# A change to a kernel

A Trainium2 kernel in Tile for eight cores. Each change is traced through the code before it is run; then its result is given, and at the end why.

## The inputs

From the reference program:

~~~python
D_MODEL = 2048
BATCH = 1
SEQ = 512
DEPTH = 1
PLE_DIM = 256
CHUNK = 128
SGU_GROUPS = 8
SGU_GROUP_DIM = 128
SGU_WIDTH = SGU_GROUPS * SGU_GROUP_DIM
SB_HEADS = 8
SB_HEAD_DIM = 128
SB_WIDTH = SB_HEADS * SB_HEAD_DIM
Q_BLOCK = 128
FFN_HIDDEN = ((8 * D_MODEL + 3 * 256 - 1) // (3 * 256)) * 256
EPS = 1e-6
IN_COLS = 2 * SGU_WIDTH + 3 * SB_WIDTH + 2 * D_MODEL
kernel_name = "hybrid_sgu_stickbreaking_block"
_drawn_inputs = setup_float32
def setup_float32(seed: int = 0) -> dict:
    key = jax.random.key(0)
    ks = jax.random.split(key, 20)
    f = jnp.float32
    def nrm(k, shape, fan_in):
        return jax.random.normal(k, shape, f) * (fan_in ** -0.5)
    def gain(k, shape):
        return 1.0 + 0.05 * jax.random.normal(k, shape, f)
    return {
        "x": jax.random.normal(ks[0], (BATCH, SEQ, D_MODEL), f),
        "p": jax.random.normal(ks[1], (DEPTH, BATCH, SEQ, PLE_DIM), f),
        "attn_norm_g": gain(ks[2], (DEPTH, D_MODEL)),
        "w_in": nrm(ks[3], (DEPTH, D_MODEL, IN_COLS), D_MODEL),
        "sgu_norm_g": gain(ks[4], (DEPTH, SGU_GROUPS, SGU_GROUP_DIM)),
        "w_s": nrm(ks[5], (DEPTH, SGU_GROUPS, CHUNK, CHUNK), CHUNK),
        "b_s": 1.0 + 0.1 * jax.random.normal(ks[6], (DEPTH, SGU_GROUPS, CHUNK), f),
        "q_norm_g": gain(ks[7], (DEPTH, SB_HEAD_DIM)),
        "k_norm_g": gain(ks[8], (DEPTH, SB_HEAD_DIM)),
        "w_up_a": nrm(ks[9], (DEPTH, SGU_WIDTH, D_MODEL), SGU_WIDTH),
        "w_up_b": nrm(ks[10], (DEPTH, SB_WIDTH, D_MODEL), SB_WIDTH),
        "w_o": nrm(ks[11], (DEPTH, D_MODEL, D_MODEL), D_MODEL),
        "ffn_norm_g": gain(ks[12], (DEPTH, D_MODEL)),
        "w_ffn_in": nrm(ks[13], (DEPTH, D_MODEL, 2 * FFN_HIDDEN), D_MODEL),
        "w_ffn_out": nrm(ks[14], (DEPTH, FFN_HIDDEN, D_MODEL), FFN_HIDDEN),
        "ple_norm_g": gain(ks[15], (DEPTH, D_MODEL)),
        "w_ple_gate": nrm(ks[16], (DEPTH, D_MODEL, D_MODEL), D_MODEL),
        "w_ple": nrm(ks[17], (DEPTH, PLE_DIM, D_MODEL), PLE_DIM),
    }
def setup_float32(seed=0):
    import zlib
    import numpy as np
    out = dict(_drawn_inputs(seed))
    spreads = {}
    factors = {'sgu_norm_g': 5.143, 'q_norm_g': 7.316, 'k_norm_g': 7.445, 'ple_norm_g': 22.925}
    for name, (base, spread) in spreads.items():
        noise = np.random.default_rng([zlib.crc32(name.encode()), seed]).standard_normal(out[name].shape)
        drawn = base * np.exp(spread * noise) if base else spread * noise
        out[name] = __import__('jax').numpy.asarray(drawn.astype(out[name].dtype))
    for name, factor in factors.items():
        out[name] = (out[name] * factor).astype(out[name].dtype)
    return out
def setup_inputs():
    return {k: jnp.asarray(v).astype(jnp.bfloat16) for k, v in setup_float32(0).items()}
~~~

## The kernel

This version passes the check below.

~~~python
from concourse import bass, mybir
import concourse.tile as tile
BF = mybir.dt.bfloat16
F32 = mybir.dt.float32
AF = mybir.ActivationFunctionType
OP = mybir.AluOpType
GROUPS = [list(range(8))]
ALL = ("core_a", "core_b", "hbm")
EPS = 1e-6
D = 2048
KT = 16
FF = 5632
FL = 704
CH = 256
DEPTH = 4
NB = 6
def input_shard_spec():
    return {
        "w_s": (None, ALL, None, None),
        "b_s": (None, ALL, None),
        "sgu_norm_g": (None, ALL, None),
        "w_up_a": (None, None, ALL),
        "w_up_b": (None, None, ALL),
        "w_o": (None, None, ALL),
        "w_ffn_out": (None, ALL, None),
    }
def kernel(tc, ins, outs):
    nc = tc.nc
    out = outs[0]
    x = ins["x"][0]
    w_in = ins["w_in"][0]
    w_ff = ins["w_ffn_in"][0]
    sp_pid = nc.sync.partition_id()
    ve_pid = nc.vector.partition_id()
    ac_pid = nc.scalar.partition_id()
    from contextlib import ExitStack
    with ExitStack() as es:
        cp = es.enter_context(tc.tile_pool(name="cst", bufs=1))
        wp = es.enter_context(tc.tile_pool(name="wts", bufs=1))
        a8 = es.enter_context(tc.tile_pool(name="a8", bufs=4))
        a4 = es.enter_context(tc.tile_pool(name="a4", bufs=10))
        kp = es.enter_context(tc.tile_pool(name="keep", bufs=1))
        sp = es.enter_context(tc.tile_pool(name="work", bufs=2))
        pm = es.enter_context(tc.tile_pool(name="pm", bufs=NB, space=bass.MemoryType.PSUM))
        pt = es.enter_context(tc.tile_pool(name="pt", bufs=2, space=bass.MemoryType.PSUM))
        def big8(name, shape=None, dt=BF):
            return a8.tile(shape or [128, 4128], dt, name=name, tag="a8")
        def big4(name):
            return a4.tile([128, 2048], BF, name=name, tag="a4")
        def bank(name, dt=F32):
            return pm.tile([128, 512 if dt == F32 else 1024], dt, name=name, tag="pm")
        def tbank(name):
            return pt.tile([128, 1024], BF, name=name, tag="pt")
        ident = cp.tile([128, 128], BF, name="ident")
        ident2 = cp.tile([128, 128], BF, name="ident2")
        identf = cp.tile([128, 128], F32, name="identf")
        tri = cp.tile([128, 128], BF, name="tri")
        nones = cp.tile([128, 128], BF, name="nones")
        onesf = cp.tile([128, 128], F32, name="onesf")
        onec = cp.tile([128, 2], BF, name="onec")
        mask = cp.tile([128, 2, 256], BF, name="mask")
        mhalf = cp.tile([128, 6], F32, name="mhalf")
        for t, v in ((ident, 1.0), (ident2, 2.0), (identf, 1.0)):
            nc.gpsimd.memset(t[:], 0.0)
            nc.gpsimd.affine_select(out=t[:], in_=t[:], compare_op=OP.not_equal, fill=v, base=0,
                                    pattern=[[-1, 128]], channel_multiplier=1)
        nc.gpsimd.memset(mhalf[:], -0.5)
        nc.gpsimd.memset(tri[:], -1.0)
        nc.gpsimd.affine_select(out=tri[:], in_=tri[:], compare_op=OP.is_gt, fill=0.0, base=0,
                                pattern=[[-1, 128]], channel_multiplier=1)
        nc.vector.memset(nones[:], -1.0)
        nc.vector.memset(onesf[:], 1.0)
        nc.vector.memset(onec[:], 1.0)
        nc.gpsimd.memset(mask[:], 1.0)
        nc.gpsimd.affine_select(out=mask[:, 0, :], in_=mask[:, 0, :], compare_op=OP.is_gt, fill=0.0, base=0,
                                pattern=[[1, 256]], channel_multiplier=-1)
        nc.gpsimd.affine_select(out=mask[:, 1, :], in_=mask[:, 1, :], compare_op=OP.is_gt, fill=0.0, base=-128,
                                pattern=[[1, 256]], channel_multiplier=-1)
        gr = cp.tile([64, 128], BF, name="gr")
        grA = cp.tile([16, 128], BF, name="grA")
        nc.vector.memset(gr[:], 0.0)
        nc.scalar.dma_start(out=grA[:], in_=ins["attn_norm_g"][0].rearrange("(k p) -> k p", p=128))
        ws = cp.tile([128, 128], BF, name="ws")
        bB = cp.tile([128, 128], BF, name="bB")
        xt = {}
        loads = []
        ev = {}
        ld = {"t": 2.0, "depth": DEPTH}
        def load(o, i_, nm=None, mb=1.0, half=False):
            b = nc.sync.dma_start(out=o, in_=i_)
            n_ = ld["depth"]
            if len(loads) >= n_:
                tc.add_manual_dep(b.ins, loads[-n_].ins.name,
                                  mybir.DependencyInfo(mybir.DependencyClass.Sync, mybir.DependencyReason.DATA),
                                  reason="bounded loads in flight")
            loads.append(b)
            ld["t"] += mb * (6.2 if half else 3.1)
            if nm:
                ev[nm] = ld["t"] + 1.0
        def load_x(t):
            xt[t] = big4(f"xt{t}")
            load(xt[t][:], x[128 * t:128 * t + 128, :], f"x{t}", 0.5)
        wn = wp.tile([128, KT, 512], BF, name="wn", tag="wA", bufs=1)
        wu = wp.tile([128, KT, 128], BF, name="wu", tag="wu", bufs=1)
        wg = wp.tile([128, KT, 512], BF, name="wg", tag="wB", bufs=1)
        wua, wub = big4("wua"), big4("wub")
        wos = [big4("wo0"), big4("wo1")]
        wo3 = [t[:].rearrange("p (k c) -> p k c", k=8) for t in wos]
        wf = [wp.tile([128, 2, 2 * FL], BF, name=f"wf{i}", tag="wf", bufs=8) for i in range(8)]
        def rows(ap, k0, k1):
            return ap[128 * k0:128 * k1].rearrange("(k p) c -> p k c", p=128)
        wfd = ins["w_ffn_out"][0]
        def load_wg(h):
            for g in range(2):
                load(wg[:, 8 * g:8 * g + 8, 256 * h:256 * h + 256],
                     rows(w_in[:, bass.ds(sp_pid * 256 + 5120 + 2048 * h, 256)], 8 * g, 8 * g + 8), f"wg{h}{g}", 0.5)
        load_x(0)
        load_x(1)
        load_wg(0)
        load_x(2)
        load_x(3)
        for i, nm in enumerate(("ffn_norm_g", "ple_norm_g")):
            nc.sync.dma_start(out=gr[16 * i:16 * i + 16, :], in_=ins[nm][0].rearrange("(k p) -> k p", p=128))
        for i, nm in enumerate(("sgu_norm_g", "q_norm_g", "k_norm_g")):
            nc.sync.dma_start(out=gr[32 + i:33 + i, :], in_=ins[nm][0:1, :] if i else ins[nm][0])
        nc.sync.dma_start(out=ws[:], in_=ins["w_s"][0, 0])
        nc.sync.dma_start(out=bB[:], in_=ins["b_s"][0, 0].partition_broadcast(128))
        load_wg(1)
        for s in range(4):
            for q in range(4):
                load(wn[:, 4 * s:4 * s + 4, 128 * q:128 * q + 128],
                     rows(w_in[:, bass.ds(sp_pid * 128 + 1024 * (q + 1), 128)], 4 * s, 4 * s + 4), f"wn{s}", 0.125, True)
        for h in range(2):
            load(wu[:, 8 * h:8 * h + 8, :], rows(w_in[:, bass.ds(sp_pid * 128, 128)], 8 * h, 8 * h + 8), "wu", 0.25, True)
        xo = cp.tile([128, 4, 256], BF, name="xo")
        for i, w_ in enumerate((wua, wub)):
            load(w_[:].rearrange("p (k c) -> p k c", k=8), rows(ins[("w_up_a", "w_up_b")[i]][0], 0, 8), f"wup{i}", 0.5)
        for h in range(2):
            load(wo3[h], rows(ins["w_o"][0], 8 * h, 8 * h + 8), "wo", 0.5)
        load(xo[:], rows(x[:, bass.ds(sp_pid * 256, 256)], 0, 4), "xo", 0.25)
        for i in range(8):
            load(wf[i][:, :, 0:FL], rows(w_ff[:, bass.ds(sp_pid * FL, FL)], 2 * i, 2 * i + 2), None, 0.35)
            load(wf[i][:, :, FL + 64:2 * FL],
                 rows(w_ff[:, bass.ds(sp_pid * FL + FF, 640)], 2 * i, 2 * i + 2), None, 0.32)
            load(wf[i][:, :, FL:FL + 64],
                 rows(w_ff[:, bass.ds(sp_pid * FL + (FF + 640), 64)], 2 * i, 2 * i + 2), f"wf{i}", 0.07)
        nc.scalar.preload_act_table_set("gelu_apprx_tanh_and_others")
        pg = tbank("pg")
        nc.tensor.transpose(pg[:, 0:16], grA[:], ident[0:16, 0:16])
        gA = cp.tile([128, 16], F32, name="gA")
        nc.vector.tensor_copy(gA[:], pg[:, 0:16])
        gT = cp.tile([128, 64], F32, name="gT")
        gF, gP, gS = gT[:, 0:16], gT[:, 16:32], gT[:, 32:33]
        gqk = cp.tile([128, 1], F32, name="gqk")
        gFo = cp.tile([128, 2], F32, name="gFo")
        wsT = cp.tile([128, 128], BF, name="wsT")
        kT = kp.tile([128, 512], BF, name="kT")
        vA = kp.tile([128, 4, 128], BF, name="vA")
        def rsqrt(ss, n, scale, eps, nm):
            ms = sp.tile([128, n], F32, name="ms_" + nm, tag="ms")
            nc.vector.tensor_scalar(ms[:], ss, scale, eps, OP.mult, OP.add)
            r = sp.tile([128, n], F32, name="r_" + nm, tag="rs", bufs=4)
            nc.gpsimd.tensor_tensor(r[:], ms[:], mhalf[:, 0:n], OP.pow)
            return r
        st = {}
        clk = [0.0]
        free = [NB]
        act_set = ["gelu_apprx_tanh_and_others"]
        lock = []
        def mm(o, l, r, n, start, stop, **kw):
            nc.tensor.matmul(o, l, r, start=start, stop=stop, **kw)
            clk[0] += n * 0.000512
        def tr(o, i_, idn, cost=0.107):
            nc.tensor.transpose(o, i_, idn)
            clk[0] += cost
        def post(nm, lat=0.0):
            ev[nm] = clk[0] + lat
        def acq(n=1):
            while free[0] < n:
                yield lambda: free[0] >= n
            free[0] -= n
        def rel(n=1):
            free[0] += n
        SETS = {AF.Gelu_apprx_tanh: ("gelu_apprx_tanh_and_others",), AF.Exp: ("natural_log_exp_and_others",),
                AF.Ln: ("natural_log_exp_and_others",), AF.Silu: ("silu_and_others",),
                AF.Tanh: ("gelu_apprx_tanh_and_others", "silu_and_others")}
        def tact(o, i_, f, **kw):
            if act_set[0] not in SETS[f]:
                act_set[0] = SETS[f][-1 if "attn1" in ev else 0]
                nc.scalar.preload_act_table_set(act_set[0])
            nc.scalar.activation(o, i_, f, **kw)
        def unlocked():
            while lock:
                yield lambda: not lock
        def when(c):
            if c is None:
                return 0.0
            if isinstance(c, str):
                return ev.get(c)
            if callable(c):
                return 0.0 if c() else None
            return c
        def run(gens):
            live = [[g, None] for g in gens]
            while live:
                best, soon = None, None
                for e in live:
                    w = when(e[1])
                    if w is None:
                        continue
                    if w <= clk[0]:
                        best = e
                        break
                    if soon is None or w < soon:
                        soon = w
                if best is None:
                    assert soon is not None, "nothing can run"
                    clk[0] = soon
                    continue
                try:
                    best[1] = next(best[0])
                except StopIteration:
                    live.remove(best)
        def exchange(dst, src, sem_tag, **pat):
            with tc.collective(replica_groups=GROUPS, shared_outs=[dst], sems=1, stream=sem_tag) as cc:
                inc = cc.remote_dma_broadcast_einops(dst, src, remote_sem=cc.sems[0], **pat)
                cc.wait_inc(cc.sems[0], inc, acquire=[dst])
        def g_x(t):
            c, tt = t // 2, t % 2
            yield f"x{t}"
            if tt == 0:
                st["h", c] = big8(f"hT{c}")[:, 0:4096].rearrange("p (k t) -> p k t", k=KT)
            h3 = st["h", c]
            xx = xt[t]
            s1 = sp.tile([128, 1], F32, name=f"s1{t}", tag="s1")
            s2 = sp.tile([128, 2], F32, name=f"s2{t}", tag="s2")
            jk = [sp.tile([128, 1024], BF, name=f"jk{t}{h}", tag="f512", bufs=4) for h in range(2)]
            nc.scalar.activation(jk[0][:], xx[:, 0:1024], AF.Square, accum_out=s2[:, 0:1])
            if t == 0:
                nc.vector.scalar_tensor_tensor(jk[1][:], xx[:, 1024:2048], 1.0, xx[:, 1024:2048],
                                               OP.mult, OP.mult, accum_out=s2[:, 1:2])
            else:
                nc.scalar.activation(jk[1][:], xx[:, 1024:2048], AF.Square, accum_out=s2[:, 1:2])
                yield clk[0] + 2.5
            nc.vector.tensor_add(s1[:], s2[:, 0:1], s2[:, 1:2])
            r = rsqrt(s1[:], 1, 1.0 / D, EPS, f"x{t}")
            nc.vector.tensor_scalar(xx[:], xx[:], r[:, 0:1], None, OP.mult)
            yield clk[0] + (3.5 if t == 0 else 2.0)
            for g in range(2):
                pb = tbank(f"px{t}{g}")
                p3 = pb[:].rearrange("p (k t) -> p k t", k=8)
                for k in range(8):
                    kk = 8 * g + k
                    tr(p3[:, k, :], xx[:, 128 * kk:128 * kk + 128], ident[:])
                if g and t in (0, 2):
                    for k in range(8):
                        nc.scalar.mul(h3[:, 8 + k, 128 * tt:128 * tt + 128], p3[:, k, :], gA[:, 8 + k:9 + k])
                else:
                    nc.vector.tensor_tensor(h3[:, 8 * g:8 * g + 8, 128 * tt:128 * tt + 128], p3,
                                            gA[:, 8 * g:8 * g + 8].unsqueeze(2).to_broadcast([128, 8, 128]), OP.mult)
                if g == 0:
                    yield None
            post(f"h{t}", 1.3)
        def g_ws():
            yield ev["x3"] + 3.0
            pw = tbank("pw")
            nc.tensor.transpose(pw[:, 0:128], ws[:], ident[:])
            nc.tensor.transpose(pw[:, 128:192], gr[:], ident[0:64, 0:64])
            nc.vector.tensor_copy(gT[:], pw[:, 128:192])
            nc.vector.scalar_tensor_tensor(gqk[:], gT[:, 33:34], 128.0 ** -0.5, gT[:, 34:35], OP.mult, OP.mult)
            nc.vector.tensor_scalar(gFo[:], gF[:, bass.ds(ve_pid * 2, 2)], 0.5, None, OP.mult)
            nc.vector.tensor_copy(wsT[:], pw[:, 0:128])
            nc.gpsimd.affine_select(out=wsT[:], in_=wsT[:], compare_op=OP.is_ge, fill=0.0, base=0,
                                    pattern=[[1, 128]], channel_multiplier=-1)
        def g_nat(c):
            yield f"h{2 * c}"
            yield f"h{2 * c + 1}"
            yield "wn0"
            yield from acq(2)
            h3 = st["h", c]
            pss = [bank(f"pn{2 * c + tt}") for tt in range(2)]
            for s in range(4):
                yield f"wn{s}"
                for tt in range(2):
                    for k in range(4 * s, 4 * s + 4):
                        mm(pss[tt][:], h3[:, k, 128 * tt:128 * tt + 128], wn[:, k, :], 512, k == 0, k == KT - 1)
                    yield None
            qT = sp.tile([128, 256], BF, name=f"qT{c}", tag="k2", bufs=6)
            st["qT", c] = qT
            vns, qk = [], []
            yield from unlocked()
            s6 = sp.tile([128, 2, 3], F32, name=f"s6{c}", tag="s3")
            vgs = []
            for tt in range(2):
                t = 2 * c + tt
                ps = pss[tt]
                vg = sp.tile([128, 128], F32, name=f"vg{t}", tag="f256", bufs=4)
                jq = sp.tile([128, 128], BF, name=f"jq{t}", tag="jq")
                jv = sp.tile([128, 128], BF, name=f"jv{t}", tag="jv")
                tact(vg[:], ps[:, 0:128], AF.Gelu_apprx_tanh)
                nc.scalar.activation(jq[:], ps[:, 128:256], AF.Square, accum_out=s6[:, tt, 1:2])
                nc.scalar.activation(jq[:], ps[:, 256:384], AF.Square, accum_out=s6[:, tt, 2:3])
                nc.vector.scalar_tensor_tensor(jv[:], vg[:], 1.0, vg[:], OP.mult, OP.mult, accum_out=s6[:, tt, 0:1])
                nc.scalar.copy(vA[:, t, :], ps[:, 384:512])
                vgs.append(vg)
            r = rsqrt(s6[:].rearrange("p a b -> p (a b)"), 6, 1.0 / 128, EPS, f"n{c}")
            yield clk[0] + 3.0
            for tt in range(2):
                t = 2 * c + tt
                qkn = sp.tile([128, 2, 128], BF, name=f"qkn{t}", tag="qn")
                nc.vector.tensor_tensor(qkn[:], pss[tt][:, 128:384].rearrange("p (a b) -> p a b", a=2),
                                        r[:, 3 * tt + 1:3 * tt + 3].unsqueeze(2).to_broadcast([128, 2, 128]), OP.mult)
                qk.append((qkn[:, 0, :], qkn[:, 1, :]))
            for tt in range(2):
                vn = sp.tile([128, 128], BF, name=f"vn{2 * c + tt}", tag="vn")
                nc.vector.tensor_scalar(vn[:], vgs[tt][:], r[:, 3 * tt:3 * tt + 1], None, OP.mult)
                vns.append(vn)
            rel(2)
            st["vn", c] = vns
            post(f"vn{c}", 1.8)
            yield clk[0] + 1.2
            for tt in range(2):
                t = 2 * c + tt
                pb = tbank(f"pq{t}")
                tr(pb[:, 0:128], qk[tt][0], ident[:])
                tr(pb[:, 128:256], qk[tt][1], ident[:])
                nc.vector.tensor_scalar(qT[:, 128 * tt:128 * tt + 128], pb[:, 0:128], gqk[:, 0:1], None, OP.mult)
                nc.scalar.copy(kT[:, 128 * t:128 * t + 128], pb[:, 128:256])
            post(f"qk{c}", 0.7)
        def g_u(c):
            yield f"h{2 * c}"
            yield f"h{2 * c + 1}"
            yield "wu"
            yield from acq(1)
            h3 = st["h", c]
            ps = bank(f"pu{c}")
            for k in range(KT):
                mm(ps[:, 0:256], wu[:, k, :], h3[:, k, :], 256, k == 0, k == KT - 1)
                if k == 7:
                    yield None
            yield from unlocked()
            uT = sp.tile([128, 256], F32, name=f"uT{c}", tag="f256", bufs=4)
            tact(uT[:], ps[:, 0:256], AF.Gelu_apprx_tanh)
            yield f"vn{c}"
            ya = sp.tile([128, 256], BF, name=f"ya{c}", tag="k2", bufs=6)
            for tt in range(2):
                sl = slice(128 * tt, 128 * tt + 128)
                sl2 = slice(256 + 128 * tt, 256 + 128 * tt + 128)
                mm(ps[:, sl2], st["vn", c][tt][:], wsT[:], 128, True, True)
                m1 = sp.tile([128, 128], F32, name=f"mx{c}{tt}", tag="dg")
                nc.vector.scalar_tensor_tensor(m1[:], ps[:, sl2], gS, bB[:], OP.mult, OP.add)
                nc.vector.tensor_tensor(ya[:, sl], m1[:], uT[:, sl], OP.mult)
            rel(1)
            yaT = big4(f"yaT{c}")
            st["yaT", c] = yaT
            exchange(yaT[:].rearrange("p (r t) -> p r t", r=8), ya[:], f"a{c}", repeat="R p t -> S p R t")
            post(f"ya{c}", 6.0)
        def g_g(c, i):
            early = c == 0 and i == 0
            yield f"h{2 * c}"
            if not early:
                yield f"h{2 * c + 1}"
            yield f"wg{i}0"
            if ("tg", c) not in st:
                st["tg", c] = kp.tile([128, 4, 256], BF, name=f"tg{c}", tag="tg", bufs=2)
            tg = st["tg", c]
            h3 = st["h", c]
            yield from acq(1)
            ps = bank(f"pgg{c}{i}")
            p3 = ps[:].rearrange("p (a t) -> p a t", a=2)
            for t0, t1 in (((0, 128), (128, 256)) if early else ((0, 256),)):
                if t0:
                    yield f"h{2 * c + 1}"
                for a in range(2):
                    m = 2 * i + a
                    for k in range(KT):
                        if k == 8:
                            yield f"wg{i}1"
                        mm(p3[:, a, t0:t1], wg[:, k, 128 * m:128 * m + 128], h3[:, k, t0:t1], t1 - t0,
                           k == 0, k == KT - 1)
                    yield None
            yield from unlocked()
            tact(tg[:, 2 * i:2 * i + 2, :], p3, AF.Tanh, scale=0.5)
            rel(1)
            post(f"tg{c}{i}", 1.0)
        def g_attn(c):
            for cc_ in range(c + 1):
                yield f"qk{cc_}"
            yield from acq(c + 3)
            yield from unlocked()
            lock.append(c)
            qT = st["qT", c]
            order = list(reversed(range(c + 1)))
            sps, lbs, pzs, azs = {}, {}, {}, {}
            for p in order:
                pzs[p] = bank(f"pz{c}{p}")
                for j in range(2):
                    kb = 2 * p + j
                    mm(pzs[p][:, 256 * j:256 * j + 256], kT[:, 128 * kb:128 * kb + 128], qT[:], 256, True, True)
            for p in order:
                azs[p] = sp.tile([128, 512], F32, name=f"az{c}{p}", tag="f512", bufs=4)
                nc.scalar.activation(azs[p][:], pzs[p][:], AF.Abs)
                tact(azs[p][:], azs[p][:], AF.Exp, scale=-1.0)
                tact(azs[p][:], azs[p][:], AF.Ln, bias=1.0)
            yield clk[0] + 2.6
            for p in order:
                s_ = sp.tile([128, 512], BF, name=f"sp{c}{p}", tag="k1", bufs=8)
                nc.vector.scalar_tensor_tensor(s_[:], pzs[p][:], 0.0, azs[p][:], OP.max, OP.add)
                if p == c:
                    nc.vector.tensor_tensor(s_[:], s_[:], mask[:].rearrange("p a t -> p (a t)"), OP.mult)
                lb = sp.tile([128, 512], F32, name=f"lb{c}{p}", tag="f512", bufs=4)
                nc.vector.scalar_tensor_tensor(lb[:], pzs[p][:], 0.0, azs[p][:], OP.min, OP.subtract)
                sps[p] = s_
                lbs[p] = lb
            yield clk[0] + 1.6
            po = bank(f"po{c}")
            nkb = 2 * (c + 1)
            ws_ = {}
            for p in order:
                pc = bank(f"pc{c}{p}")
                for j in range(2):
                    kb = 2 * p + j
                    o = pc[:, 256 * j:256 * j + 256]
                    rest = list(range(kb + 1, nkb))
                    mm(o, tri[:], sps[p][:, 256 * j:256 * j + 256], 256, True, len(rest) == 0)
                    for n, kk in enumerate(rest):
                        mm(o, nones[:], sps[kk // 2][:, 256 * (kk % 2):256 * (kk % 2) + 256], 256,
                           False, n == len(rest) - 1)
                lb = lbs[p]
                nc.vector.tensor_tensor(lb[:], pc[:], lb[:], OP.add)
                w_ = sp.tile([128, 512], BF, name=f"w{c}{p}", tag="k1", bufs=8)
                tact(w_[:], lb[:], AF.Exp)
                if p == c:
                    nc.vector.tensor_tensor(w_[:], w_[:], mask[:].rearrange("p a t -> p (a t)"), OP.mult)
                ws_[p] = w_
                if p:
                    yield clk[0] + 0.8
            lock.clear()
            post(f"attn{c}")
            yield clk[0] + 2.0
            for p in order:
                for j in range(2):
                    kb = 2 * p + j
                    mm(po[:, 0:256], vA[:, kb, :], ws_[p][:, 256 * j:256 * j + 256], 256,
                       p == c and j == 0, p == 0 and j == 1)
            yb = sp.tile([128, 256], BF, name=f"yb{c}", tag="k2", bufs=6)
            nc.vector.tensor_copy(yb[:], po[:, 0:256])
            rel(c + 3)
            ybT = big4(f"ybT{c}")
            st["ybT", c] = ybT
            exchange(ybT[:].rearrange("p (r t) -> p r t", r=8), yb[:], f"b{c}", repeat="R p t -> S p R t")
            post(f"yb{c}", 5.0)
        def g_s3(c):
            yield f"ya{c}"
            yield "wup0"
            yield from acq(3)
            mg = sp.tile([128, 512], BF, name=f"mg{c}", tag="k1", bufs=8)
            ms = []
            for i in range(2):
                if i:
                    yield "wup1"
                    yield f"yb{c}"
                pa = bank(f"pup{c}{i}")
                pas = [pa[:, 0:256], pa[:, 256:512] if i == 0 else bank(f"puq{c}")[:, 0:256]]
                w3 = (wua, wub)[i][:].rearrange("p (k c) -> p k c", k=8)
                y = st[("yaT", "ybT")[i], c]
                for m in range(2):
                    for k in range(8):
                        mm(pas[m], w3[:, k, 128 * m:128 * m + 128],
                           y[:, 256 * k:256 * k + 256], 256, k == 0, k == 7)
                    if m == 0 and i == 0:
                        yield None
                yield f"tg{c}{i}"
                tg = st["tg", c]
                mi = sp.tile([128, 512], F32, name=f"m{c}{i}", tag="f512", bufs=4)
                if i == 0:
                    nc.vector.scalar_tensor_tensor(mi[:].rearrange("p (a t) -> p a t", a=2), tg[:, 0:2, :], 1.0,
                                                   pa[:].rearrange("p (a t) -> p a t", a=2), OP.add, OP.mult)
                else:
                    for m in range(2):
                        sl = slice(256 * m, 256 * m + 256)
                        nc.vector.scalar_tensor_tensor(mi[:, sl], tg[:, 2 + m, :], 1.0, pas[m], OP.add, OP.mult)
                        nc.vector.tensor_add(mg[:, sl], mi[:, sl], ms[0][:, sl])
                ms.append(mi)
                rel(1 + i)
            mT = big8(f"mT{c}")
            st["mT", c] = mT
            exchange(mT[:, 0:4096].rearrange("p (r t) -> p r t", r=8), mg[:], f"m{c}", repeat="R p t -> S p R t")
            post(f"m{c}", 6.0)
        def g_s4(c):
            yield f"m{c}"
            yield "wo"
            yield "xo"
            yield from acq(2)
            mT = st["mT", c]
            pm_ = [bank(f"px1{c}{m}") for m in range(2)]
            xs = kp.tile([128, 516], BF, name=f"xs{c}")
            sq = sp.tile([128, 512], BF, name=f"sq{c}", tag="k1", bufs=8)
            for m in range(2):
                sl = slice(256 * m, 256 * m + 256)
                for k in range(KT):
                    mm(pm_[m][:, 0:256], wo3[k // 8][:, k % 8, 128 * m:128 * m + 128],
                       mT[:, 256 * k:256 * k + 256], 256, k == 0, False)
                for tt in range(2):
                    mm(pm_[m][:, 128 * tt:128 * tt + 128],
                       xo[:, 2 * c + tt, 128 * m:128 * m + 128], ident2[:], 128, False, tt == 1)
                nc.scalar.activation(sq[:, sl], pm_[m][:, 0:256], AF.Square, scale=0.5)
                nc.vector.tensor_scalar(xs[:, sl], pm_[m][:, 0:256], gFo[:, m:m + 1], None, OP.mult)
            yield clk[0] + 0.5
            pss = pm_[0][:, 256:260]
            for tt in range(2):
                for m in range(2):
                    mm(pss[:, tt:tt + 1], sq[:, 256 * m + 128 * tt:256 * m + 128 * tt + 128],
                       onec[:, 0:1], 1, m == 0, m == 1)
            nc.vector.tensor_copy(xs[:, 512:514], pss[:, 0:2])
            nc.vector.tensor_tensor(xs[:, 514:516], pss[:, 0:2], xs[:, 512:514], OP.subtract)
            xr = sp.tile([128, 8, 2, 32], BF, name=f"xr{c}", tag="k1", bufs=8)
            for m in range(2):
                nc.vector.tensor_scalar(xr[:, :, m, :], pm_[m][:, 0:256].rearrange("p (s t) -> p s t", s=8), 0.5, None,
                                        OP.mult)
            rel(2)
            x1 = big8(f"x1{c}")
            st["x1", c] = x1
            exchange(x1[:].rearrange("p (r t) -> p r t", r=8), xs[:], f"x{c}", repeat="R p t -> S p R t")
            xown = kp.tile([128, 8, 2, 32], BF, name=f"xown{c}")
            st["xown", c] = xown
            exchange(xown[:].rearrange("p r i t -> p r (i t)"), xr[:].rearrange("p s i t -> p s (i t)"), f"w{c}",
                     rearrange="R p S f -> S p R f")
            post(f"x1{c}", 5.5)
        def g_s5(c):
            yield f"x1{c}"
            x1 = st["x1", c]
            x3 = x1[:].rearrange("p (r t) -> p r t", r=8)
            ss = sp.tile([128, 2], F32, name=f"ss{c}", tag="ssx")
            nc.vector.tensor_reduce(ss[:], x3[:, :, 512:516].rearrange("p r (h t) -> p t r h", h=2),
                                    mybir.AxisListType.XY, OP.add)
            r = rsqrt(ss[:], 2, 1.0 / D, EPS, f"f{c}")
            dgs = []
            for tt in range(2):
                dg = sp.tile([128, 128], F32, name=f"dg{c}{tt}", tag="dg")
                nc.vector.tensor_scalar(dg[:], identf[:], r[:, tt:tt + 1], None, OP.mult)
                dgs.append(dg)
            act = kp.tile([128, 6, 256], BF, name=f"act{c}")
            st["act", c] = act
            post(f"rs{c}", 2.5)
            yield "wf7"
            def ff(o, col):
                for k in range(KT):
                    mm(o, wf[k // 2][:, k % 2, col:col + 128],
                       x3[:, k // 2, 256 * (k % 2):256 * (k % 2) + 256], 256, k == 0, k == KT - 1)
            for i in range(6):
                yield from acq(1)
                ps = bank(f"pf{c}{i}")
                tm = sp.tile([128, 512], F32, name=f"tm{c}{i}", tag="f512", bufs=4)
                sg = sp.tile([128, 256], F32, name=f"sg{c}{i}", tag="f256", bufs=4)
                if i < 5:
                    ff(ps[:, 0:256], 128 * i)
                    yield None
                    ff(ps[:, 256:512], 768 + 128 * i)
                else:
                    ff(ps[:, 0:256], 640)
                if i == 0:
                    yield f"rs{c}"
                    yield from acq(1)
                    prb = bank(f"prb{c}")
                    rB = sp.tile([128, 256], F32, name=f"rB{c}", tag="rB", bufs=1)
                    for tt in range(2):
                        mm(prb[:, 128 * tt:128 * tt + 128], onesf[:], dgs[tt][:], 512, True, True)
                    nc.vector.tensor_copy(rB[:], prb[:, 0:256])
                    rel(1)
                yield from unlocked()
                if i < 5:
                    nc.vector.tensor_tensor(tm[:].rearrange("p (a t) -> p a t", a=2),
                                            ps[:].rearrange("p (a t) -> p a t", a=2),
                                            rB[:].unsqueeze(1).to_broadcast([128, 2, 256]), OP.mult)
                    tact(sg[:], tm[:, 0:256], AF.Silu)
                    nc.vector.tensor_tensor(act[:, i, :], sg[:], tm[:, 256:512], OP.mult)
                else:
                    nc.vector.tensor_tensor(tm[:, 0:256], ps[:, 0:256], rB[:], OP.mult)
                    tact(sg[0:64, :], tm[0:64, 0:256], AF.Silu)
                    nc.vector.tensor_tensor(act[0:64, 5, :], sg[0:64, :], tm[64:128, 0:256], OP.mult)
                rel(1)
                yield None
            post(f"act{c}", 1.6)
            post(f"s5{c}")
        def g_wfo():
            yield "nat1"
            ld["depth"] = 3
            ta = wp.tile([128, 4, D], BF, name="wfo0", tag="wA", bufs=1)
            tb = wp.tile([128, 4, D], BF, name="wfo1", tag="wB", bufs=1)
            st["wfo1"] = tb
            for i in range(4):
                for h in range(2):
                    load(ta[:, i, 1024 * h:1024 * h + 1024], wfd[128 * i:128 * i + 128, 1024 * h:1024 * h + 1024])
            for h in range(2):
                load(tb[:, 0, 1024 * h:1024 * h + 1024], wfd[512:640, 1024 * h:1024 * h + 1024])
            load(tb[0:64, 1, :], wfd[640:704, :])
            st["wfo"] = [ta[:, k, :] for k in range(4)] + [tb[:, 0, :], tb[0:64, 1, :]]
            post("wfo")
        def g_s6(c):
            yield "wfo"
            yield f"s5{c}"
            act = st["act", c]
            part = big8(f"part{c}")
            r4 = big8(f"r4{c}")
            st["r4", c] = r4
            for h in range(2):
                p4 = part[:, 2048 * h:2048 * h + 2048].rearrange("p (s m t) -> p s m t", s=8, m=8)
                for q in range(4):
                    mm_ = 4 * h + q
                    yield from acq(1)
                    ps = bank(f"po{c}{mm_}")
                    if mm_ == 0:
                        for a in range(2):
                            for k in range(5):
                                mm(ps[:, 256 * a:256 * a + 256], st["wfo"][k][:, 128 * a:128 * a + 128],
                                   act[:, k, :], 256, k == 0, False)
                            if a == 0:
                                mm(ps[:, 0:256], st["wfo"][5][:, 0:128], act[0:64, 5, :], 256, False, True)
                        mm(ps[:, 256:512], st["wfo"][5][:, 128:256], act[0:64, 5, :], 256, False, True)
                    else:
                        for a in range(2):
                            m = 2 * mm_ + a
                            for k in range(6):
                                mm(ps[:, 256 * a:256 * a + 256], st["wfo"][k][:, 128 * m:128 * m + 128],
                                   act[0:64 if k == 5 else 128, k, :], 256, k == 0, k == 5)
                    for a in range(2):
                        src = ps[:, 256 * a:256 * a + 256].rearrange("p (s t) -> p s t", s=8)
                        (nc.scalar.copy if a else nc.vector.tensor_copy)(p4[:, :, 2 * q + a, :], src)
                    rel(1)
                    yield None
                exchange(r4[:, 2048 * h:2048 * h + 2048].rearrange("p (r f) -> p r f", r=8),
                         part[:, 2048 * h:2048 * h + 2048].rearrange("p (s f) -> p s f", s=8), f"f{c}{h}",
                         rearrange="R p S f -> S p R f")
                post(f"r4{c}{h}", 3.5)
            post(f"s6{c}")
        def g_gate(part):
            slots = []
            if part == 0:
                yield "ple_ld"
                slots = [big4(f"wgt{i}")[:] for i in range(8)]
                tb = st["wfo1"]
                slots += [tb[:, 2, :], tb[:, 3, :]]
                slots.append(wp.tile([128, 2048], BF, name="wgt10", tag="wu", bufs=1)[:])
            elif part == 1:
                yield "s50"
                t = big8("wgt11")
                slots = [t[:, 0:2048], t[:, 2048:4096]]
            else:
                yield "s51"
                slots = [wp.tile([128, 2, 2 * FL], BF, name=f"wgt{13 + i}", tag="wf", bufs=8)[:].rearrange(
                    "p a b -> p (a b)")[:, 0:2048] for i in range(3)]
            cols = st.setdefault("wgt", [])
            for sl in slots:
                j, h = len(cols) // 4, len(cols) % 4
                v = sl.rearrange("p (k c) -> p k c", k=4)
                for q in range(2):
                    load(v[:, 2 * q:2 * q + 2, :], rows(ins["w_ple_gate"][0][:, 512 * j:512 * j + 512],
                                                        4 * h + 2 * q, 4 * h + 2 * q + 2))
                cols.append(v)
                yield clk[0] + 1.0
            post(f"gate{part}", 8.0)
        def g_ple():
            yield "px11"
            wpl = []
            for k in range(2):
                t = big4(f"wple{k}")
                for h in range(2):
                    load(t[:, 1024 * h:1024 * h + 1024],
                         ins["w_ple"][0][128 * k:128 * k + 128, 1024 * h:1024 * h + 1024])
                wpl.append(t)
            pns = []
            for c in range(2):
                pn = sp.tile([32, 256], BF, name=f"pn{c}", tag="pn")
                nc.sync.dma_start(out=pn[:], in_=ins["p"][0, 0][bass.ds(sp_pid * 32 + CH * c, 32), :])
                pns.append(pn)
            post("ple_ld")
            yield clk[0] + 12.0
            for c in range(2):
                pn = pns[c]
                pb = tbank(f"pp{c}")
                for k in range(2):
                    tr(pb[:, 32 * k:32 * k + 32], pn[:, 128 * k:128 * k + 128], ident[0:32, 0:32])
                pT = sp.tile([128, 64], BF, name=f"pT{c}", tag="pT")
                nc.scalar.copy(pT[:], pb[:, 0:64])
                yield clk[0] + 1.0
                yield from acq(1)
                ps = bank(f"pple{c}")
                for k in range(2):
                    for j in range(4):
                        mm(ps[32 * j:32 * j + 32, :], pT[:, 32 * k:32 * k + 32],
                           wpl[k][:, 512 * j:512 * j + 512], 128, k == 0, k == 1, tile_position=(0, 32 * j))
                plh = kp.tile([128, 512], F32, name=f"plh{c}", tag="tg", bufs=2)
                nc.scalar.mul(plh[:], ps[:], 0.5)
                rel(1)
                st["plh", c] = plh
        r6 = []
        def g_s7(c):
            yield f"r4{c}0"
            yield "gate2"
            r4 = st["r4", c]
            plh = st["plh", c]
            if not r6:
                r6.extend(big4(f"r6{n}") for n in range(2))
            xg = sp.tile([128, 512], BF, name=f"xg{c}", tag="k1", bufs=8)
            sq = sp.tile([128, 512], BF, name=f"sq7{c}", tag="k1", bufs=8)
            x2T = sp.tile([128, 512], BF, name=f"x2T{c}", tag="k1", bufs=8)
            xw = st["xown", c][:].rearrange("p r i t -> p (r i t)")
            yield from acq(4)
            px = bank(f"px2{c}")
            pgs = [bank(f"pg7{c}{n}") for n in range(2)]
            pn_ = bank(f"pn7{c}")
            def total(h):
                hs = slice(256 * h, 256 * h + 256)
                for r_ in range(8):
                    mm(px[:, hs], ident[:], r4[:, 2048 * h + 256 * r_:2048 * h + 256 * r_ + 256], 256, r_ == 0, False)
                mm(px[:, hs], ident[:], xw[:, hs], 256, False, True)
                nc.vector.tensor_tensor(xg[:, hs].rearrange("p (k t) -> p k t", k=8),
                                        px[:, hs].rearrange("p (k t) -> p k t", k=8),
                                        gP[:, 8 * h:8 * h + 8].unsqueeze(2).to_broadcast([128, 8, 32]), OP.mult)
                nc.scalar.activation(sq[:, hs], px[:, hs], AF.Square)
                nc.scalar.copy(x2T[:, hs], px[:, hs])
            def gate(h, n):
                for k in range(8 * h, 8 * h + 8):
                    for j in range(4):
                        mm(pgs[n][32 * j:32 * j + 32, 0:256], xg[:, 32 * k:32 * k + 32],
                           st["wgt"][4 * j + k // 4][:, k % 4, 256 * n:256 * n + 256], 64, k == 0, k == KT - 1,
                           tile_position=(0, 32 * j))
            def squares(h):
                for k in range(8 * h, 8 * h + 8):
                    for j in range(4):
                        mm(px[32 * j:32 * j + 32, h:h + 1], sq[:, 32 * k:32 * k + 32], onec[:, 0:1], 8,
                           k == 8 * h, k == 8 * h + 7, tile_position=(0, 32 * j))
            def back(h):
                for kk in range(4):
                    for j in (2 * h, 2 * h + 1):
                        k = 4 * j + kk
                        mm(pn_[32 * j:32 * j + 32, 128 * kk:128 * kk + 128], x2T[:, 32 * k:32 * k + 32],
                           ident[:], 32, True, True, tile_position=(0, 32 * j))
            total(0)
            yield clk[0] + 0.9
            gate(0, 0)
            yield None
            gate(0, 1)
            squares(0)
            back(0)
            base = sp.tile([128, 512], F32, name=f"base{c}", tag="f512", bufs=4)
            ms = sp.tile([128, 2], F32, name=f"ms7{c}", tag="s2")
            nc.vector.tensor_scalar(ms[:, 0:1], px[:, 0:1], 4.0 / D, 4.0 * EPS, OP.mult, OP.add)
            nc.vector.tensor_tensor(base[0:64, :], pn_[0:64, :], plh[0:64, :], OP.add)
            yield f"r4{c}1"
            total(1)
            yield clk[0] + 0.7
            squares(1)
            nc.vector.scalar_tensor_tensor(ms[:, 1:2], px[:, 1:2], 4.0 / D, ms[:, 0:1], OP.mult, OP.add)
            rh = sp.tile([128, 1], F32, name=f"rh{c}", tag="rs", bufs=4)
            nc.gpsimd.tensor_tensor(rh[:], ms[:, 1:2], mhalf[:, 0:1], OP.pow)
            back(1)
            nc.vector.tensor_tensor(base[64:128, :], pn_[64:128, :], plh[64:128, :], OP.add)
            th = sp.tile([128, 512], F32, name=f"th{c}", tag="f512", bufs=4)
            fin = sp.tile([128, 512], BF, name=f"fin{c}", tag="k1", bufs=8)
            for n in range(2):
                gate(1, n)
                hs = slice(256 * n, 256 * n + 256)
                tact(th[:, hs], pgs[n][:, 0:256], AF.Tanh, scale=rh[:, 0:1])
                nc.vector.tensor_tensor(th[:, hs], th[:, hs], plh[:, hs], OP.mult)
                nc.vector.tensor_tensor(fin[:, hs], th[:, hs], base[:, hs], OP.add)
                r3 = r6[n][:].rearrange("p (r n) -> p r n", r=8)
                exchange(r3, fin[:, hs], f"o{c}{n}", repeat="R p n -> S p R n")
                for j in range(4):
                    nc.sync.dma_start(
                        out=out[0, CH * c:CH * c + CH, 512 * j + 256 * n:512 * j + 256 * n + 256].rearrange(
                            "(r t) n -> t r n", t=32),
                        in_=r3[32 * j:32 * j + 32, :, :])
                yield None
            rel(4)
        def after(gen, nm, lat=0.0):
            yield from gen
            post(nm, lat)
        E_ = mybir.EngineType
        clk[0] = 4.0
        with tc.manual_schedule(engines={E_.PE, E_.Activation, E_.DVE}):
            run([g_x(0), g_x(1), g_x(2), g_x(3), g_ws(), after(g_nat(0), "nat0"), g_u(0), g_attn(0),
                 g_s3(0), g_s4(0), g_g(0, 0), g_g(0, 1), after(g_nat(1), "nat1"), after(g_wfo(), "-"), g_u(1),
                 g_attn(1), g_s3(1), after(g_s4(1), "px11"), g_g(1, 0), g_g(1, 1), g_ple(),
                 g_gate(0), g_s5(0), g_gate(1), g_s6(0), g_s5(1), g_gate(2), g_s6(1), g_s7(0), g_s7(1)])
~~~

## The check

Each version is built for the chip and then run in the instruction-level simulator with its race detector on. The run must end, and the outputs must be finite and agree with the reference within bounds. A version can fail by a data race, a semaphore race, a deadlock, NaN or inf, wrong values, a read of memory that it has not written, or a refusal by the build. The simulator fills memory that was never written with NaN and refuses most reads of bytes that still belong to an earlier tile. Tile gives a tile its slot at its first write; tiles of one tag take their slots in the order in which the code first writes them, while other ready work may be reordered; a deadlock over slots is found when the kernel is built. The race detector takes semaphore waits and drains, with what follows from them, as order. Queue order serves between TensorE's matmuls and transposes, except in the row-tile case below; on another engine it does not order a compute instruction's write after an earlier compute instruction's read, whatever the distance. It also counts as data races, when nothing orders them, two engines on one PSUM bank and 32-partition quadrant, reads included; two matmuls from different row tiles of one tiling mode into one bank and quadrant; and two Pool instructions in which different Q7 cores both read or both write the same 16 partitions, the cores being counted from each operand's start partition. A wait on an engine's compute instruction covers its earlier compute instructions. Most reads of SBUF or PSUM bytes last written under another tensor's name are refused, padding included.

## Change 1, to the kernel above

~~~diff
--- before.py
+++ after.py
@@ -541,6 +541,7 @@
                 nc.vector.tensor_scalar(dg[:], identf[:], r[:, tt:tt + 1], None, OP.mult)
                 dgs.append(dg)
             act = kp.tile([128, 6, 256], BF, name=f"act{c}")
+            nc.vector.memset(act[64:128, 5, :], 0.0)
             st["act", c] = act
             post(f"rs{c}", 2.5)
             yield "wf7"
@@ -587,15 +588,18 @@
             yield "nat1"
             ld["depth"] = 3
             ta = wp.tile([128, 4, D], BF, name="wfo0", tag="wA", bufs=1)
-            tb = wp.tile([128, 4, D], BF, name="wfo1", tag="wB", bufs=1)
-            st["wfo1"] = tb
             for i in range(4):
                 for h in range(2):
                     load(ta[:, i, 1024 * h:1024 * h + 1024], wfd[128 * i:128 * i + 128, 1024 * h:1024 * h + 1024])
+            yield "tg10"
+            yield "tg11"
+            tb = wp.tile([128, 4, D], BF, name="wfo1", tag="wB", bufs=1)
+            st["wfo1"] = tb
+            nc.vector.memset(tb[64:128, 1, :], 0.0)
             for h in range(2):
                 load(tb[:, 0, 1024 * h:1024 * h + 1024], wfd[512:640, 1024 * h:1024 * h + 1024])
             load(tb[0:64, 1, :], wfd[640:704, :])
-            st["wfo"] = [ta[:, k, :] for k in range(4)] + [tb[:, 0, :], tb[0:64, 1, :]]
+            st["wfo"] = [ta[:, k, :] for k in range(4)] + [tb[:, 0, :], tb[:, 1, :]]
             post("wfo")
         def g_s6(c):
             yield "wfo"
@@ -616,14 +620,14 @@
                                 mm(ps[:, 256 * a:256 * a + 256], st["wfo"][k][:, 128 * a:128 * a + 128],
                                    act[:, k, :], 256, k == 0, False)
                             if a == 0:
-                                mm(ps[:, 0:256], st["wfo"][5][:, 0:128], act[0:64, 5, :], 256, False, True)
-                        mm(ps[:, 256:512], st["wfo"][5][:, 128:256], act[0:64, 5, :], 256, False, True)
+                                mm(ps[:, 0:256], st["wfo"][5][:, 0:128], act[:, 5, :], 256, False, True)
+                        mm(ps[:, 256:512], st["wfo"][5][:, 128:256], act[:, 5, :], 256, False, True)
                     else:
                         for a in range(2):
                             m = 2 * mm_ + a
                             for k in range(6):
                                 mm(ps[:, 256 * a:256 * a + 256], st["wfo"][k][:, 128 * m:128 * m + 128],
-                                   act[0:64 if k == 5 else 128, k, :], 256, k == 0, k == 5)
+                                   act[:, k, :], 256, k == 0, k == 5)
                     for a in range(2):
                         src = ps[:, 256 * a:256 * a + 256].rearrange("p (s t) -> p s t", s=8)
                         (nc.scalar.copy if a else nc.vector.tensor_copy)(p4[:, :, 2 * q + a, :], src)
@@ -648,6 +652,7 @@
                 slots = [t[:, 0:2048], t[:, 2048:4096]]
             else:
                 yield "s51"
+                ld["depth"] = 6
                 slots = [wp.tile([128, 2, 2 * FL], BF, name=f"wgt{13 + i}", tag="wf", bufs=8)[:].rearrange(
                     "p a b -> p (a b)")[:, 0:2048] for i in range(3)]
             cols = st.setdefault("wgt", [])
@@ -749,6 +754,7 @@
             nc.vector.tensor_scalar(ms[:, 0:1], px[:, 0:1], 4.0 / D, 4.0 * EPS, OP.mult, OP.add)
             nc.vector.tensor_tensor(base[0:64, :], pn_[0:64, :], plh[0:64, :], OP.add)
             yield f"r4{c}1"
+            yield "s61"
             total(1)
             yield clk[0] + 0.7
             squares(1)
@@ -759,20 +765,25 @@
             nc.vector.tensor_tensor(base[64:128, :], pn_[64:128, :], plh[64:128, :], OP.add)
             th = sp.tile([128, 512], F32, name=f"th{c}", tag="f512", bufs=4)
             fin = sp.tile([128, 512], BF, name=f"fin{c}", tag="k1", bufs=8)
-            for n in range(2):
-                gate(1, n)
-                hs = slice(256 * n, 256 * n + 256)
-                tact(th[:, hs], pgs[n][:, 0:256], AF.Tanh, scale=rh[:, 0:1])
+            np_ = 2 if c == 0 else 4
+            w = 512 // np_
+            late = []
+            for n in range(np_):
+                if c == 0 or n % 2 == 0:
+                    gate(1, n * w // 256)
+                hs = slice(w * n, w * n + w)
+                o = w * n % 256
+                tact(th[:, hs], pgs[n * w // 256][:, o:o + w], AF.Tanh, scale=rh[:, 0:1])
                 nc.vector.tensor_tensor(th[:, hs], th[:, hs], plh[:, hs], OP.mult)
                 nc.vector.tensor_tensor(fin[:, hs], th[:, hs], base[:, hs], OP.add)
-                r3 = r6[n][:].rearrange("p (r n) -> p r n", r=8)
+                r3 = r6[n * w // 256][:, 8 * o:8 * o + 8 * w].rearrange("p (r n) -> p r n", r=8)
                 exchange(r3, fin[:, hs], f"o{c}{n}", repeat="R p n -> S p R n")
                 for j in range(4):
-                    nc.sync.dma_start(
-                        out=out[0, CH * c:CH * c + CH, 512 * j + 256 * n:512 * j + 256 * n + 256].rearrange(
-                            "(r t) n -> t r n", t=32),
-                        in_=r3[32 * j:32 * j + 32, :, :])
+                    late.append((n, out[0, CH * c:CH * c + CH, 512 * j + w * n:512 * j + w * n + w].rearrange(
+                        "(r t) n -> t r n", t=32), r3[32 * j:32 * j + 32, :, :]))
                 yield None
+            for n, o, i_ in late:
+                (nc.scalar if n > 1 else nc.sync).dma_start(out=o, in_=i_)
             rel(4)
         def after(gen, nm, lat=0.0):
             yield from gen
@@ -783,4 +794,4 @@
             run([g_x(0), g_x(1), g_x(2), g_x(3), g_ws(), after(g_nat(0), "nat0"), g_u(0), g_attn(0),
                  g_s3(0), g_s4(0), g_g(0, 0), g_g(0, 1), after(g_nat(1), "nat1"), after(g_wfo(), "-"), g_u(1),
                  g_attn(1), g_s3(1), after(g_s4(1), "px11"), g_g(1, 0), g_g(1, 1), g_ple(),
-                 g_gate(0), g_s5(0), g_gate(1), g_s6(0), g_s5(1), g_gate(2), g_s6(1), g_s7(0), g_s7(1)])
+                 g_gate(0), g_s5(0), g_gate(1), g_s6(0), g_s5(1), g_gate(2), g_s7(0), g_s6(1), g_s7(1)])
~~~

### Trace

1. The hunks, in order.
 - g_s5: a DVE memset of `act[64:128, 5, :]`, pool keep.
 - g_wfo: `tb` (tag wB, after `wg`) is created after "tg10" and "tg11"; a DVE memset fills `tb[64:128, 1, :]`; entry 5 of `st["wfo"]` becomes 128 rows.
 - g_s6: the k = 5 matmuls take 128 rows.
 - g_gate(2): `ld["depth"] = 6`.
 - g_s7: `yield "s61"` before `total(1)`.
 - g_s7 tail: four 128-wide pieces for c = 1, halves of `r6`, stores collected in `late`, and n > 1 stored from the scalar queue.
 - run list: g_s7(0) moves ahead of g_s6(1).

2. K = 128 operands: is every byte of block 5 written? The rows `act[0:64, 5, :]` come from the i = 5 multiply and rows 64–127 from the memset, both under the name act{c}. `tb[0:64, 1, :]` is loaded from `wfd[640:704, :]` and rows 64–127 are zeroed over all 2048 columns. The products of the new rows are 0·0, so the sum keeps its value. The memsets are legal VectorE writes to SBUF starting at partition 64. The new matmuls use all four row groups, as blocks 0–4 do, so no second row tile enters the bank.

3. Group flags for mm_ = 0: a = 0 runs k = 0..4 and then block 5 with stop. a = 1 starts afterwards, runs k = 0..4, and its block 5 follows the loop. The Trainium skill's PSUM page states that `first_mm` clears the bits of the whole bank over its quadrants; here the second start comes only after the first group has closed, so no partial sum is lost.

4. Can the DVE memset of `tb` block for ever? It is the first write of the second wB tile, so it waits for the release of `wg`, and DVE keeps code order. All reads of `wg` must therefore be issued earlier without needing later DVE work. g_g(1,0) and g_g(1,1) post tg10 and tg11 after their last matmul and tanh. g_g(0,0) and g_g(0,1) are not named by the new yields. They stand earlier in the list, need h0 and h1 where the others need h2 and h3, and share the `acq(1)`, wg and lock conditions; run() takes the first ready entry, so they finish first. g_s3(0), which needs tg00 and tg01, gives no opposite dependency. All readers are in the trace before the memset, and the wait is on earlier PE work only.

5. Is `st["wfo1"]` set when g_gate(0) reads it? That waits for ple_ld, posted after px11, after g_s4(1), after g_s3(1). g_s3(1) yields `tg{c}{i}` for both halves, and g_wfo stands before it in the list, so it resumes first at the same clock. `tb` exists, and columns 2 and 3 still go to wgt8 and wgt9 after it.

6. Load depth 6: each later load depends on `loads[-6]`, which is an earlier load. The dependency only bounds loads in flight; data order comes from Tile's own tracking of each tile. No buffer relied on depth 3.

7. Run list and banks: g_s7(0) takes 4 of 6 and may pause at "s61". g_s6(1) takes one bank at a time from the other 2, and returns each with `rel(1)`. It ends with `post(f"s6{c}")`, so "s61" appears. g_s5(1) has already finished, because gate2 waits for s51. g_s7(1) needs 4 while at most 2 are free, so it cannot begin until `rel(4)` of g_s7(0). There is no circular hold of banks.

8. Tag a8 (4 slots) while g_s7(0) is paused: wgt11 and r40 live on, and part1 and r41 need two more. part0 ends with its exchanges and x11 with g_s5(1), which precedes s51. The count is wgt11, r40, part1, r41 = 4. It fits exactly, and neither part1 nor r41 needs r40 to be released, which matters because `total(1)` of c = 0 now follows g_s6(1).

9. Other tags over the pause: k1 has xg0, sq70, x2T0 of 8; f512 has base0 of 4; g_s6 allocates from neither. For a4, wgt0–7 and r60, r61 make 10 once wple0 and wple1 are released by g_ple's matmuls. These fit.

10. px during the pause: `total(0)` and its readers precede squares(0), which overwrites column 0. `ms[:, 0:1]` reads that before the pause. `total(1)` starts columns 256–511; its start clears bits only, and no group in that bank is open. g_s6(1) uses other banks, since two live tiles have separate ones.

11. Tail by numbers. c = 0: w = 256, o = 0, `r6[n][:, 0:2048]`, as before. c = 1, w = 128:
 - n = 0: gate(1, 0), pgs[0][:, 0:128], r6[0][:, 0:1024].
 - n = 1: no gate, pgs[0][:, 128:256], r6[0][:, 1024:2048].
 - n = 2: gate(1, 1), pgs[1][:, 0:128], r6[1][:, 0:1024].
 - n = 3: pgs[1][:, 128:256], r6[1][:, 1024:2048].

 Output columns are 512j + 128n to +128, so every j covers 0..511 once. Each r3 view is 8 × 128 elements, written in full by its exchange before its store.

12. Does delaying the stores leave `r6` unprotected? If c = 1 exchanges were traced before c = 0 stores, the stores would read new data. The loop over `late` precedes `rel(4)`, and by step 7 g_s7(1) cannot pass `acq(4)` before it. Tile then sees the stores as earlier readers, and the exchange declares `shared_outs=[dst]`. o10 and o11 write disjoint halves, the way f{c}0 and f{c}1 write halves of r4.

13. Scalar-queue stores: only n = 2 and 3 of c = 1 use them, and they come after every tanh in code. The ACT sequencer's wait on o12 and o13 therefore holds up no producer. The DMA page allows plain copies from ACT. Their DRAM ranges are disjoint from the sync ones.

14. Two more exchanges, o12 and o13, each take one semaphore under its own stream name. Any builder limit on streams is not printed. The source rows are 256 B, and the w{c} exchange already moves 128 B pieces.

15. No fault was found. The riskiest access is the DVE first write of `tb` into the slot of `wg`, closed by `yield "tg11"`; next is the reuse of `r6`, closed by `rel(4)` after the stores. A pass is the forecast, with the remaining doubt in collective internals.

Verdict before the run: it passes the check (chance of passing: 84 in 100).

### Result

The version passed the check.

## Why change 1 passed

A near version deadlocked:

~~~text
concourse.bass_interp.DeadlockException: Deadlock detected!
Tile x11_1206 (needed by I-1208, InstRemoteDMABroadcastHostgenTriggerAnt from kernel.py::225) is waiting for a slot of tag 'a8' of pool 'a8' (bufs=4); all of that tag's slots are held by hT1_307, mT0_777, mT1_1054, x10_999.
Tile wfo1_818 (needed by I-819, InstMemset from kernel.py::593) is waiting for a slot of tag 'wB' of pool 'wts' (bufs=1); all of that tag's slots are held by wg_162.
If the tiles on a line above must be live at the same time, raise bufs= for their tag or give some of them another tag.
[cut]
~~~

From that version to this one (the hunks that bear on the fault; 2 others are left out):

~~~diff
--- before.py
+++ after.py
@@ -589,10 +589,12 @@
             ld["depth"] = 3
             ta = wp.tile([128, 4, D], BF, name="wfo0", tag="wA", bufs=1)
+            for i in range(4):
+                for h in range(2):
+                    load(ta[:, i, 1024 * h:1024 * h + 1024], wfd[128 * i:128 * i + 128, 1024 * h:1024 * h + 1024])
+            yield "tg10"
+            yield "tg11"
             tb = wp.tile([128, 4, D], BF, name="wfo1", tag="wB", bufs=1)
             st["wfo1"] = tb
             nc.vector.memset(tb[64:128, 1, :], 0.0)
-            for i in range(4):
-                for h in range(2):
-                    load(ta[:, i, 1024 * h:1024 * h + 1024], wfd[128 * i:128 * i + 128, 1024 * h:1024 * h + 1024])
             for h in range(2):
                 load(tb[:, 0, 1024 * h:1024 * h + 1024], wfd[512:640, 1024 * h:1024 * h + 1024])
~~~

The riskiest place is the first write of `tb`. Its tag wB has `bufs=1`, so `wfo1` gets a slot only when `wg` is released, after the last matmul of g_g(1,0) and g_g(1,1). The first write is now `nc.vector.memset(tb[64:128, 1, :], 0.0)`, on an engine that `tc.manual_schedule` keeps in code order.

The lines that keep it right are `yield "tg10"` and `yield "tg11"`. Those events are posted after the gate matmuls and tanh, and g_g(0,·) comes earlier, so every reader of `wg` is traced before the memset.

The near version issued the memset straight after `yield "nat1"`. Its message names exactly that: `wfo1_818`, needed by `I-819, InstMemset`, waits for wB held by `wg_162`. DVE stood at the memset while remaining readers of `wg` were still to come, likely behind PE work that needed later DVE results. The line about `x11_1206` is likely a consequence: `hT1_307` is also read by g_g(1,·). The cycle beyond the two slots is not printed.

In the starting kernel the first write of `tb` was a sync-queue load, so waiting for the slot did not stop DVE. The deciding rule comes from the message and the checker's slot rule, with DVE's order from the code.

The trace in hindsight. Step 4 decided it: it asked whether the memset of `tb` could block DVE for ever and closed that with tg10, tg11 and the list order. The recounts hold: four a8 tiles in step 8, ten a4 tiles in step 9, and step 11's halves `r6[0][:, 1024:2048]` and `r6[1][:, 1024:2048]`. Step 14 rested on an unprinted builder limit for streams; the pass settles that o12 and o13 build. It also settles step 12's delayed stores and step 7's pause at "s61" for the checker, not for the chip.

To carry over. When a compute-engine memset becomes the first write of a tile in a `bufs=1` tag, under a schedule that keeps that engine in code order, check that every reader of the tile holding the slot is traced before it.
